# A change to a kernel

A Trainium2 kernel in Tile for eight cores. Each change is traced through the code before it is run; then its result is given, and at the end why.

## The inputs

From the reference program:

~~~python
D_MODEL = 1024
BATCH = 1
SEQ = 2048
DEPTH = 1
GRID_W = 64
CTX_LEN = 256
CHUNK = 64
GLA_HEADS = 4
GLA_DK = 64
GLA_DV = 128
GLA_GATE_RANK = 16
GLA_GATE_TAU = 16.0
RET_HEADS = 4
RET_DK = 128
RET_DV = 128
RET_GAMMA_EXP0 = 5
ROPE_BASE = 10000.0
N_EXPERTS = 16
EC_CAPACITY_FACTOR = 2
EXPERT_FF = 1408
N_ADA = 6
EPS = 1e-6
GLA_QK = GLA_HEADS * GLA_DK
GLA_V = GLA_HEADS * GLA_DV
RET_QK = RET_HEADS * RET_DK
RET_V = RET_HEADS * RET_DV
MIX_WIDTH = GLA_V + RET_V
IN_WIDTHS = (GLA_QK, GLA_QK, GLA_V, 2 * GLA_GATE_RANK, GLA_V, RET_QK, RET_QK, RET_V, RET_V)
IN_WIDTH = sum(IN_WIDTHS)
IN_SPLIT_POINTS = tuple(int(p) for p in np.cumsum(IN_WIDTHS)[:-1])
kernel_name = 'hybrid_gla_retention_ec_moe_dit_block'
F32 = jnp.float32
_drawn_inputs = setup_float32
def setup_float32(seed: int = 0) -> dict:
    key = jax.random.key(0)
    ks = jax.random.split(key, 24)
    n = lambda k, shape, s: jax.random.normal(k, shape, F32) * s
    logit0 = jnp.asarray(np.log(2.0 ** (RET_GAMMA_EXP0 + np.arange(RET_HEADS)) - 1.0), F32)
    return {
        'x': n(ks[0], (BATCH, SEQ, D_MODEL), 1.0),
        'c': n(ks[1], (BATCH, D_MODEL), 1.0),
        'ctx': n(ks[2], (BATCH, CTX_LEN, D_MODEL), 1.0),
        'c_ctx': n(ks[3], (D_MODEL,), 1.0),
        'w_ada': n(ks[4], (DEPTH, D_MODEL, N_ADA * D_MODEL), 0.02),
        'b_ada': n(ks[5], (DEPTH, N_ADA * D_MODEL), 0.02),
        'norm1_w': 1.0 + n(ks[6], (DEPTH, D_MODEL), 0.02),
        'w_in': n(ks[7], (DEPTH, D_MODEL, IN_WIDTH), D_MODEL ** -0.5),
        'gla_gate_w': n(ks[8], (DEPTH, 2, GLA_GATE_RANK, GLA_QK), GLA_GATE_RANK ** -0.5),
        'gla_gate_b': n(ks[9], (DEPTH, 2, GLA_QK), 0.1),
        'ret_decay_logit': logit0[None, None, :] + n(ks[10], (DEPTH, 2, RET_HEADS), 0.05),
        'gla_norm_w': 1.0 + n(ks[11], (DEPTH, GLA_V), 0.02),
        'ret_norm_w': 1.0 + n(ks[12], (DEPTH, RET_V), 0.02),
        'w_out': n(ks[13], (DEPTH, MIX_WIDTH, D_MODEL), MIX_WIDTH ** -0.5),
        'norm2_w': 1.0 + n(ks[14], (DEPTH, D_MODEL), 0.02),
        'w_router': n(ks[15], (DEPTH, D_MODEL, N_EXPERTS), D_MODEL ** -0.5),
        'w_exp_gate': n(ks[16], (DEPTH, N_EXPERTS, D_MODEL, EXPERT_FF), D_MODEL ** -0.5),
        'w_exp_up': n(ks[17], (DEPTH, N_EXPERTS, D_MODEL, EXPERT_FF), D_MODEL ** -0.5),
        'w_exp_down': n(ks[18], (DEPTH, N_EXPERTS, EXPERT_FF, D_MODEL), EXPERT_FF ** -0.5),
        'final_norm_w': 1.0 + n(ks[19], (D_MODEL,), 0.02),
    }
def setup_float32(seed=0):
    import zlib
    import numpy as np
    out = dict(_drawn_inputs(seed))
    spreads = {}
    factors = {'norm1_w': 4.719,
     'gla_gate_b': 5.069,
     'gla_norm_w': 8.0,
     'ret_norm_w': 8.0,
     'norm2_w': 5.996,
     'final_norm_w': 2.841}
    for name, (base, spread) in spreads.items():
        noise = np.random.default_rng([zlib.crc32(name.encode()), seed]).standard_normal(out[name].shape)
        drawn = base * np.exp(spread * noise) if base else spread * noise
        out[name] = jnp.asarray(drawn.astype(out[name].dtype))
    for name, factor in factors.items():
        out[name] = (out[name] * factor).astype(out[name].dtype)
    return out
def setup_inputs():
    return {k: jnp.asarray(v).astype(jnp.bfloat16) for k, v in setup_float32(0).items()}
~~~

## The kernel

This version passes the check below. Parts that the changes do not touch are left out, as marked.

~~~python
from contextlib import ExitStack
from itertools import chain as chain_
import ml_dtypes
import numpy as np
import concourse.bass as bass
from concourse import mybir
from concourse.kernels.custom_comms import mesh
from concourse.libnrt import CoreAddress, get_dma_mask_from_physical, logical_to_physical_core_id
BF = mybir.dt.bfloat16
F32 = mybir.dt.float32
I32 = mybir.dt.int32
AF = mybir.ActivationFunctionType
OP = mybir.AluOpType
AX = mybir.AxisListType
G8 = [list(range(8))]
ALL = ("core_a", "core_b", "hbm")
EPS = 1e-6
# ... lines 18 to 23 stand in the diff
        "w_ada": (None, None, ALL),
        "b_ada": (None, ALL),
        "w_exp_gate": (None, ALL, None, None),
        "w_exp_up": (None, ALL, None, None),
        "w_exp_down": (None, ALL, None, None),
    }
BFN = ml_dtypes.bfloat16
PA, PP = {}, {}
def _pack(parts, where):
    cols, off = [], 0
    for name, a in parts:
        if a.dtype == np.int32:
            a = np.ascontiguousarray(a).view(np.uint16).view(BFN)
        else:
            a = a.astype(BFN)
        where[name] = (off, off + a.shape[1])
        cols.append(a)
        off += a.shape[1]
    return np.ascontiguousarray(np.concatenate(cols, axis=1))
def _tables():
# ... lines 44 to 51 left out
    tok = np.arange(256).reshape(2, 128).T
    posk = np.stack([255 - tok, tok], axis=2).astype(np.float32).reshape(128, 4)
# ... lines 54 to 70 left out
    t["P"] = _pack(
        [
            ("lt", (p < q).astype(np.float32)),
            ("io256", np.broadcast_to(n[None, :], (128, 256))),
# ... lines 75 to 92 left out
    t["ident"] = np.eye(128).astype(BFN)
# ... lines 94 to 98 left out
def rank0_links(arm):
    first = arm.logical - arm.logical % 8
    phys = [logical_to_physical_core_id(first + r, 0) for r in range(8)]
    return CoreAddress.from_physical(phys[0]), [get_dma_mask_from_physical(p, phys[0]) for p in phys]
def kernel(tc, ins, outs, dump=None):
    nc = tc.nc
    T = {k: nc.inline_tensor(v, name="tab_" + k) for k, v in _tables().items()}
# ... lines 106 to 108 left out
    with ExitStack() as es:
        persist = es.enter_context(tc.sbuf_pool(name="persist", bufs=1))
        poolW = es.enter_context(tc.sbuf_pool(name="poolW", bufs=1))
        dramp = es.enter_context(tc.tile_pool(name="dramp", bufs=1, space=bass.MemoryType.DRAM))
        psR = es.enter_context(tc.psum_pool(name="psR", bufs=8))
        esA = ExitStack()
        poolA = esA.enter_context(tc.sbuf_pool(name="poolA", bufs=1))
        def rot(shape, dt=F32, name="rot"):
            return psR.tile(shape, dt, name=name, tag="rot")
        def quad(name):
            return [[rot([128, 512], F32, name) for _ in range(2)] for _ in range(2)]
        def k4t_(shape, dt, name):
            return poolA.tile(shape, dt, name=name, tag="kb4", bufs=NK4)
# ... lines 122 to 129 left out
        def bulk(out, in_, window=3):
            d = sync.dma_start(out=out, in_=in_)
            if len(chain) >= window:
                tc.add_manual_dep(d.ins, chain[-window].ins.name, SYNC, reason="bounded queue of loads")
            chain.append(d)
            return d
        def after(d, ins):
            tc.add_manual_dep(d.ins, ins.ins.name, SYNC, reason="load behind the exchange")
        identt = persist.tile([128, 128], BF, name="ident")
        ident = identt[:]
# ... lines 140 to 142 left out
        xt = persist.tile([128, 2, 1024], BF, name="xt")
        act.dma_start(out=rows[0:8, :], in_=r128(ins["c"][0, :]))
        sync.dma_start(out=ident, in_=T["ident"][:, :])
        act.dma_start(out=rows[8:16, :], in_=r128(ins["c_ctx"][:]))
        pool.dma_start(out=rows[16:22, :], in_=r128(ins["b_ada"][0, :]))
        pool.dma_start(out=rows[22:30, :], in_=r128(ins["norm1_w"][0, :]))
        bulk(xt[:], ins["x"][0].rearrange("(t p) d -> p t d", p=128))
        wada = poolW.tile([128, 8, 768], BF, name="wada", offset=57856)
        for k in range(0, 8, 4):
            bulk(wada[:, k : k + 4, :], ins["w_ada"][0, k * 128 : (k + 4) * 128, :].rearrange("(k p) n -> p k n", p=128))
        tabP = persist.tile([128, PP["posk"][1]], BF, name="tabP")
# ... lines 154 to 157 left out
        lt, io256, info, r64, ktab, posk = [tp_(n) for n in ("lt", "io256", "info", "r64", "ktab", "posk")]
        lgl = poolA.tile([128, 9], BF, name="lgl")
        sync.dma_start(out=lgl[:, 0:8], in_=ins["ret_decay_logit"][:].rearrange("o d h -> o (d h)").partition_broadcast(128).rearrange("q o c -> q (o c)"))
        sync.dma_start(out=lgl[:, 8:9], in_=ins["ret_decay_logit"][0, bass.ds(dir_s, 1), bass.ds(head_s, 1)].partition_broadcast(128).rearrange("q o c -> q (o c)"))
        wgrp = {}
        off = 0
        for a, b in ((GV, GG), (GQ, GV), (RK, RV), (RV, RG), (RQ, RK), (GG, RQ), (RG, 3616)):
            wgrp[a] = (poolW.tile([128, 8, b - a], BF, name=f"win{a}", offset=off), a, b)
            off += 16 * (b - a)
        w_in3 = ins["w_in"][0].rearrange("(k p) n -> p k n", p=128)
# ... lines 168 to 172 left out
        sync.dma_start(out=gwz[0:16, 0, :], in_=ins["gla_gate_w"][0, 0])
        sync.dma_start(out=gwz[16:32, 1, :], in_=ins["gla_gate_w"][0, 1])
        sync.dma_start(out=gwz[32:33, :, :], in_=ins["gla_gate_b"][0:1])
# ... lines 176 to 189 left out
        maskf = ta_("mask").bitcast(I32)
        sync.dma_start(out=rows2[0:8, :], in_=r128(ins["norm2_w"][0, :]))
        sync.dma_start(out=rows2[8:12, :], in_=r128(ins["gla_norm_w"][0, :]))
        sync.dma_start(out=rows2[12:16, :], in_=r128(ins["ret_norm_w"][0, :]))
        ct = k4t_([128, 2, 1024], BF, "ct")
        bulk(ct[:], ins["ctx"][0].rearrange("(t p) d -> p t d", p=128))
        wctx = poolA.tile([128, 8, 464], BF, name="wctx")
        bulk(wctx[:, :, 448:464], w_in3[:, :, bass.ds(dir_s * 16 + GZ, 16)])
        for dst, base, n in ((0, GK, 64), (64, GV, 128), (192, RK, 128), (320, RV, 128)):
            bulk(wctx[:, :, dst : dst + n], w_in3[:, :, bass.ds(head_s * n + base, n)])
        gwc = poolA.tile([17, 64], BF, name="gwc")
        sync.dma_start(out=gwc[0:16, :], in_=ins["gla_gate_w"][0, bass.ds(dir_s, 1), :, bass.ds(head_s * 64, 64)].rearrange("o r c -> (o r) c"))
        sync.dma_start(out=gwc[16:17, :], in_=ins["gla_gate_b"][0, bass.ds(dir_s, 1), bass.ds(head_s * 64, 64)])
# ... lines 203 to 209 left out
        wr = persist.tile([128, 8, 16], BF, name="wr")
        fnw = persist.tile([128, 1024], BF, name="fnw")
        pidf = persist.tile([128, 1], F32, name="pidf")
        def load_late():
            wout = poolW.tile([128, 8, 1024], BF, name="wout", offset=57856)
            bulk(wr[:], ins["w_router"][0].rearrange("(k p) e -> p k e", p=128))
            for k in range(0, 8, 2):
                bulk(wout[:, k : k + 2, :], ins["w_out"][0, k * 128 : (k + 2) * 128, :].rearrange("(k p) n -> p k n", p=128))
            bulk(fnw[:], ins["final_norm_w"][:].partition_broadcast(128))
            bulk(pidf[:], T["pid256"][bass.ds(pid_s, 1), :, :].rearrange("o p c -> (o p) c"))
            return wout
        ones = persist.tile([128, 128], BF, name="ones")
# ... lines 222 to 224 left out
        epst = persist.tile([128, 1], F32, name="epst")
# ... lines 226 to 232 left out
        esM.enter_context(tc.manual_schedule(engines={mybir.EngineType.PE, mybir.EngineType.Activation, mybir.EngineType.DVE}))
        cps = rot([128, 30], BF, "cps")
        pe.transpose(cps[:], rows[:], ident[0:30, 0:30])
        cols = persist.tile([128, 46], F32, name="cols")
# ... lines 237 to 247 left out
        def norm_a(src, name):
            ss = poolA.tile([128, 2], F32, name=name + "ss")
            xn = k4t_([128, 2, 1024], BF, name + "xn")
            for t in range(2):
                act.activation(xn[:, t, :], src[:, t, :], AF.Square, accum_out=ss[:, t : t + 1])
                rstd(ss[:, t : t + 1], 1.0 / 1024, epst[:])
            for t in range(2):
                dve.tensor_scalar_mul(xn[:, t, :], src[:, t, :], ss[:, t : t + 1])
            return xn
        def norm_b(xn):
            tps = []
            for kk in range(2):
                tp = rot([128, 4, 256], BF, "tp")
                tps.append(tp)
            for t in range(2):
                for k in range(8):
                    pe.transpose(tps[k // 4][:, k % 4, t * 128 : (t + 1) * 128], xn[:, t, k * 128 : (k + 1) * 128], ident)
            return tps
        def norm_c(tps, dstT, which, split):
            for K in range(8):
                src = tps[K // 4][:, K % 4, :]
                if split[K] == "a":
                    act.activation(dstT[:, K, :], src, AF.Identity, bias=mod[:, K, which : which + 1], scale=A1[:, K, which : which + 1])
                else:
                    dve.tensor_scalar(dstT[:, K, :], src, A1[:, K, which : which + 1], mod[:, K, which : which + 1], OP.mult, OP.add)
# ... lines 273 to 280 left out
        dve.tensor_tensor(modt[:], aps[:, :, 2:4], bc(cols[:, 16:22].unsqueeze(2), [128, 6, 2]), OP.add)
        dve.tensor_tensor(modl[:], aps[:, :, 0:2], modt[:], OP.add)
        modall = poolA.tile([128, 8, 12], F32, name="modall")
        mesh.tile_mesh_allgather_device(tc, modall[:], modl[:].rearrange("p i s -> p (i s)"), "R p f -> S p R f", replica_groups=G8)
        wout = load_late()
        def log_sigmoid(dst, src, tmp):
            act.activation(tmp, src, AF.Abs)
            act.activation(tmp, tmp, AF.Exp, scale=-1.0)
            act.activation(tmp, tmp, AF.Ln, bias=1.0)
            dve.scalar_tensor_tensor(dst, src, 0.0, tmp, OP.min, OP.subtract)
# ... lines 291 to 300 left out
        dve.scalar_tensor_tensor(A1[:], mod[:, 8:16, :], 1.0, bc(cols[:, 22:30].unsqueeze(2), [128, 8, 2]), OP.add, OP.mult)
# ... lines 302 to 324 left out
        qk = poolA.tile([128, 2, 512], BF, name="qk_", tag="qk", bufs=1)
        kr = poolA.tile([128, 2, 512], BF, name="kr", tag="kr", bufs=1)
        q1, k2, q3 = [poolA.tile([128, 2, 2, 256], BF, name=n) for n in ("q1", "k2", "q3")]
        k4 = poolA.tile([128, 2, 2, 256], BF, name="k4_", tag="k4", bufs=1)
# ... lines 329 to 333 left out
        def gla_pre(t):
            l = poolA.tile([128, 512], F32, name="la", tag="la", bufs=2)
            sp = poolA.tile([128, 512], F32, name="sp", tag="sp", bufs=2)
# ... lines 337 to 342 left out
            la.append(l)
# ... lines 344 to 348 left out
        def gla_exp(ps, sc):
            E = poolA.tile([128, 512], BF, name="E", tag="eb", bufs=4)
            act.activation(E[:], ps[:], AF.Exp, scale=sc)
            return E
        def gla_mul(eng, dst, t, lo, E):
            base = qk[:, t, lo : lo + 256].unsqueeze(1)
            eng.tensor_tensor(dst, bc(base, [128, 2, 256]), E[:].rearrange("p (d c) -> p d c", d=2), OP.mult)
        def gla_T(src, dst, eng):
            tp = rot([128, 8, 128], BF, "gtp")
            for t in range(2):
                for a in range(4):
                    pe.transpose(tp[:, a * 2 + t, :], src[t][:, a // 2, (a % 2) * 128 : (a % 2 + 1) * 128], ident)
            dv = dst[:].rearrange("p d c (t i) -> p (d c t) i", t=2)
# ... lines 362 to 365 left out
        def rope(ps, t, dst, ci):
# ... lines 367 to 371 left out
            dve.tensor_tensor(t1, psv, cosb, OP.mult)
            dve.tensor_tensor(t2, psv, sinb, OP.mult)
            dv = dst[:, t, :].rearrange("p (h c f) -> p h c f", h=4, c=2)
            pool.tensor_tensor(dv[:, :, 0, :], t1[:, :, 0, :], t2[:, :, 1, :], OP.subtract)
            pool.tensor_tensor(dv[:, :, 1, :], t2[:, :, 0, :], t1[:, :, 1, :], OP.add)
        def headT(src, dst):
            tp = rot([128, 4, 256], BF, "htp")
            for h in range(4):
                for t in range(2):
                    pe.transpose(tp[:, h, t * 128 : (t + 1) * 128], src[:, t, h * 128 : (h + 1) * 128], ident)
            act.copy(dst[:], tp[:])
        gla_pre(0)
        gla_pre(1)
        pgv.append(proj(GV, 1))
# ... lines 386 to 404 left out
        def decay_tile(h):
            e12 = poolA.tile([128, 2, 512], BF, name="e12", tag="sp", bufs=2)
# ... lines 407 to 501 left out
        ps = rot([16, 256], F32, "gzcp")
# ... lines 503 to 526 left out
        def gla_scaled(nm, src, sc, lo, eng):
            tmp[nm] = poolA.tile([128, 2, 2, 256], BF, name="t" + nm, tag="tq", bufs=3)
            for t in range(2):
                gla_mul(eng, tmp[nm][:, t], t, lo, gla_exp(src[t], sc))
# ... lines 531 to 543 left out
        for t in range(2):
            dve.tensor_scalar(kdr[:, t, :], kvc[:, t, 192:320], decc[:, t : t + 1], float(128.0 ** -0.5), OP.mult, OP.mult)
# ... lines 546 to 560 left out
        for s in range(8):
# ... lines 562 to 564 left out
            if s < 7:
                r = dir_v * (7 - 2 * s) + s
                dve.scalar_tensor_tensor(Sall[:, b : b + 1, 0:128], Sall[:, a : a + 1, 0:128], decc[:, 2:3], recv[:, bass.ds(r, 1), 0:128], OP.mult, OP.add)
                dve.scalar_tensor_tensor(Sall[:, b : b + 1, 128:256], Sall[:, a : a + 1, 128:256], Dg[:, bass.ds(r, 1)], recv[:, bass.ds(r, 1), 128:256], OP.mult, OP.add)
# ... lines 569 to 571 left out
        mesh.tile_mesh_alltoall_device(tc, rs[:], snd[:], replica_groups=G8)
# ... lines 573 to 575 left out
        qrT = poolA.tile([128, 4, 256], BF, name="qrT", tag="qk", bufs=1)
        headT(qr, qrT)
        gla_T([tmp["q3"][:, t] for t in range(2)], q3, act)
        A2c = persist.tile([128, 8], F32, name="A2c")
        dve.scalar_tensor_tensor(A2c[:], mod[:, 32:40, 0], 1.0, cols[:, 30:38], OP.add, OP.mult)
        B2c = persist.tile([128, 8], F32, name="B2c")
# ... lines 582 to 592 left out
        dve.tensor_tensor(wrf[:], wr[:], bc(A2c[:].unsqueeze(2), [128, 8, 16]), OP.mult)
        dve.tensor_copy(wrA[:, :, 0, :], wrf[:])
        dve.tensor_sub(wrA[:, :, 1, :], wrf[:], wrA[:, :, 0, :])
        P = poolA.tile([128, 2, 2, 2, 128], BF, name="P", tag="tq", bufs=3)
        for q in range(2):
            pss = []
            for d in range(2):
                ps = rot([128, 2, 2, 128], F32, "sc")
                for c in range(2):
                    for t in range(2):
                        sl = slice(t * 128, (t + 1) * 128)
                        pe.matmul(ps[:, c, t, :], k2[q * 64 : (q + 1) * 64, d, c, sl], q1[q * 64 : (q + 1) * 64, d, c, sl], start=True, stop=True)
                pss.append(ps)
# ... lines 606 to 608 left out
            dve.tensor_tensor(Pq, Pq, bc(dbl.unsqueeze(1), [128, 4, 128]), OP.mult)
# ... lines 610 to 617 left out
        g5b = persist.tile([128, 1024], F32, name="g5b")
        g2b = poolA.tile([128, 1024], BF, name="g2b", tag="sp", bufs=2)
        for v, dst in ((0, g2b), (1, g5b)):
            for half in range(2):
                ps = rot([128, 512], F32, "bps")
                for k in range(4):
                    c = v * 8 + half * 4 + k
                    for hl in range(2):
                        pe.matmul(ps[:, k * 128 : (k + 1) * 128], bc(rch[:, hl, c : c + 1], [128, 128]), ident, start=(k == 0 and hl == 0), stop=(k == 3 and hl == 1), skip_group_check=True)
                act.copy(dst[:, half * 512 : (half + 1) * 512], ps[:])
# ... lines 628 to 643 left out
        wg, wu, wd = [None, None], [None, None], [None, None]
        def load_e(dst, src, nk, step=2):
            first = None
            for a in range(0, nk, step):
                b = min(nk, a + step)
                d = bulk(dst[:, a:b, :], src[a * 128 : b * 128, :].rearrange("(k p) f -> p k f", p=128))
                first = first or d
            return first
        wg[0] = poolW.tile([128, 8, 1408], BF, name="wg0", offset=0)
        load_e(wg[0], ins["w_exp_gate"][0, 0], 8)
        wu[0] = poolW.tile([128, 8, 1408], BF, name="wu0", offset=22528)
        load_e(wu[0], ins["w_exp_up"][0, 0], 8)
# ... lines 656 to 660 left out
        for t in range(2):
            for c in range(2):
                for q in range(2):
                    rows_ = slice(q * 64, (q + 1) * 64)
                    cols_ = slice(q * 128, (q + 1) * 128)
                    for d in range(2):
# ... lines 667 to 670 left out
                        else:
                            dve.scalar_tensor_tensor(Sbd[rows_, d, c, t, cols_], rs[rows_, u, 128:256], Gd[rows_, a * 2 + d : a * 2 + d + 1], Lf[rows_, a, cols_], OP.mult, OP.add)
        for t in range(2):
            sl = slice(t * 128, (t + 1) * 128)
# ... lines 675 to 679 left out
            for h in range(4):
                for d in range(2):
                    pe.matmul(o[t][1][:, h * 128 : (h + 1) * 128], qfb[:, d, h, sl], rs[:, 2 * h + d, 0:128], start=False, stop=(h == 3 and d == 1), skip_group_check=True)
            for c in range(2):
                for d in range(2):
                    last = c == 1 and d == 1
                    pe.matmul(o[t][0][:, c * 256 : (c + 1) * 256], q3[:, d, c, sl], Sbd[:, d, c, t, :], start=False, stop=last, skip_group_check=True)
        x1 = persist.tile([128, 2, 1024], F32, name="x1")
        h2 = persist.tile([128, 2, 1024], BF, name="h2")
# ... lines 689 to 695 left out
        x1b = poolW.tile([128, 2, 1024], BF, name="x1b", offset=53248)
# ... lines 697 to 700 left out
        def hn_sq(t):
            sq = []
            for g in (1, 0):
                sq.append(poolA.tile([128, 512], F32, name="sqr", tag=("la", "tq")[t], bufs=(2, 3)[t]))
                act.activation(sq[-1][:], o[t][g][:], AF.Square)
            return sq
        def hn_sums(t, sq):
            dve.tensor_reduce(mu[:, t, :], ov_(t, 1), AX.X, OP.add)
            for g in (1, 0):
                dve.tensor_reduce(st[:, t, g * 4 : g * 4 + 4], sq[1 - g][:].rearrange("p (h f) -> p h f", h=4), AX.X, OP.add)
        def hn_stats(t):
            dve.tensor_scalar_mul(mu[:, t, :], mu[:, t, :], 1.0 / 128)
            dve.tensor_scalar(st[:, t, :], st[:, t, :], 1.0 / 128, EPS, OP.mult, OP.add)
# ... lines 714 to 716 left out
            dve.scalar_tensor_tensor(mu2[:, t, :], mu[:, t, :], -1.0, st[:, t, 4:8], OP.mult, OP.mult)
# ... lines 718 to 724 left out
        def to_feat(t, k0, split):
            tp = rot([128, 4, 128], BF, "otp")
            for k in range(4):
                pe.transpose(tp[:, k, :], on[:, t, (k0 + k) * 128 : (k0 + k + 1) * 128], ident)
            n = 4 - split
            dve.tensor_tensor(oT[:, k0 : k0 + n, t * 128 : (t + 1) * 128], tp[:, 0:n, :], bc(cols[:, 38 + k0 : 38 + k0 + n].unsqueeze(2), [128, n, 128]), OP.mult)
# ... lines 731 to 737 left out
        def apply_gla(t):
            dve.tensor_tensor(on[:, t, 0:512].rearrange("p (h f) -> p h f", h=4), ov_(t, 0), bc(st[:, t, 0:4].unsqueeze(2), [128, 4, 128]), OP.mult)
# ... lines 740 to 743 left out
        def out_half(t, k0, first):
            if first:
                pss_[t] = [rot([128, 512], F32, "wo") for _ in range(2)]
                for hf in range(2):
                    pe.matmul(pss_[t][hf][:], ident, xt[:, t, hf * 512 : (hf + 1) * 512], start=True, stop=False)
            for hf in range(2):
                for k in range(k0, k0 + 4):
                    pe.matmul(pss_[t][hf][:], oT[:, k, t * 128 : (t + 1) * 128], wout[:, k, hf * 512 : (hf + 1) * 512], start=False, stop=(not first and k == k0 + 3))
        def x1_evac(t):
# ... lines 753 to 755 left out
            if t == 0:
                for hf in range(2):
                    dve.tensor_copy(x1[:, t, hf * 512 : (hf + 1) * 512], pss[hf][:])
            for hf in range(2):
                sq = poolA.tile([128, 512], F32, name="sq2", tag="sp", bufs=2)
                act.activation(sq[:], pss[hf][:], AF.Square, accum_out=ss2[:, t, hf : hf + 1])
            dve.tensor_add(rs2[:, t : t + 1], ss2[:, t, 0:1], ss2[:, t, 1:2])
        def x1_T(t):
            tps = []
            for hf in range(2):
                tp = rot([128, 4, 128], BF, "h2tp")
                for k in range(4):
                    pe.transpose(tp[:, k, :], x1b[:, t, (hf * 4 + k) * 128 : (hf * 4 + k + 1) * 128], ident)
                tps.append(tp)
            for hf in range(2):
                dve.tensor_copy(h2T[:, hf * 4 : hf * 4 + 4, t * 128 : (t + 1) * 128], tps[hf][:])
            rstd(rs2[:, t : t + 1], 1.0 / 1024, epst[:])
        def h2_out(t):
            for hf in range(2):
                act.mul(h2[:, t, hf * 512 : (hf + 1) * 512], pss_[t][hf][:], rs2[:, t : t + 1])
            mesh.tile_mesh_allgather_device(tc, h2dv[:, :, t, :], h2[:, t, :], "R p d -> S p R d", replica_groups=G8, stream=f"h2{t}")
            if t:
                for hf in range(2):
                    act.copy(x1[:, t, hf * 512 : (hf + 1) * 512], pss_[t][hf][:])
        def router(t):
# ... lines 781 to 783 left out
            dve.scalar_tensor_tensor(lo_[:, t, 0, :], pl[:, 0:16], rs2[:, t : t + 1], cB[:], OP.mult, OP.add)
            dve.scalar_tensor_tensor(lo_[:, t, 1, :], pl[:, 16:32], rs2[:, t : t + 1], lo_[:, t, 0, :], OP.mult, OP.add)
        def softmax():
            dve.tensor_reduce(smx[:, 0, :], lo_[:, :, 1, :], AX.X, OP.max, negate=True)
            for t in range(2):
                act.activation(aff[:, t, :], lo_[:, t, 1, :], AF.Exp, bias=smx[:, 0, t : t + 1], accum_out=smx[:, 1, t : t + 1])
            dve.reciprocal(smx[:, 2, :], smx[:, 1, :])
            dve.tensor_tensor(aff[:], aff[:], bc(smx[:, 2, :].unsqueeze(2), [128, 2, 16]), OP.mult)
        dve.tensor_mul(wout[:, 3, :], wout[:, 3, :], g2b[:])
        sq0 = hn_sq(0)
        on = k4t_([128, 2, 1024], BF, "on")
# ... lines 795 to 830 left out
        affall = persist.tile([128, 8, 32], F32, name="affall")
        mesh.tile_mesh_allgather_device(tc, affall[:], aff[:].rearrange("p t e -> p (t e)"), "R p f -> S p R f", replica_groups=G8)
        h2_out(1)
        if dump:
            dump("affall", affall)
            dump("x1", x1)
            dump("h2", h2)
        esM.close()
        def evac(k, out, in_):
            if k >= 4:
                act.activation(out, in_, AF.Identity, bias=B2c[:, k : k + 1], scale=A2c[:, k : k + 1])
            else:
                dve.tensor_scalar(out, in_, A2c[:, k : k + 1], B2c[:, k : k + 1], OP.mult, OP.add)
        esA.close()
        poolB = es.enter_context(tc.sbuf_pool(name="poolB", bufs=1, reuse_waits="tile"))
        esN = ExitStack()
        esN.enter_context(tc.manual_schedule(engines={mybir.EngineType.PE, mybir.EngineType.Activation, mybir.EngineType.DVE, mybir.EngineType.SP}))
        affv = affall[:].rearrange("p r (t e) -> p e (r t)", t=2)
        infov = info.rearrange("p (e t c) -> p e t c", e=2, t=16)
        idxf = persist.tile([128, 4], F32, name="idxf")
        idx = persist.tile([128, 4], I32, name="idx")
        gate = persist.tile([128, 4], F32, name="gate")
        xe = [poolB.tile([128, 2, 1024], BF, name="xe", tag="xe", bufs=2) for _ in range(2)]
        xeT = poolB.tile([128, 8, 512], BF, name="xeT", tag="xeT", bufs=1)
        OH = poolB.tile([128, 3, 128, 16], BF, name="OH", tag="OH", bufs=1)
        zero1 = persist.tile([128, 1], F32, name="zero1")
        dve.memset(zero1[:], 0.0)
        io16 = OH[:, 2]
        pool.tensor_copy(io16, bc(io256[:, 0:128].unsqueeze(2), [128, 128, 16]))
        def topk(e):
            P_ = lambda shape, dt, name: poolB.tile(shape, dt, name=name, tag=name, bufs=2)
# ... lines 862 to 864 left out
            sel = P_([128, 6, 15], F32, "sel")
            for p in range(6):
                step = 2.0 ** (-4 * (p + 1))
                cmp = P_([128, 15, 16], BF, "cmp")
                dve.scalar_tensor_tensor(cmp[:], bc(v[:].unsqueeze(1), [128, 15, 16]), base[:], bc(ktab[:, p * 16 + 1 : (p + 1) * 16].unsqueeze(2), [128, 15, 16]), OP.subtract, OP.is_ge)
                cnt = P_([128, 15], BF, "cnt")
                with nc.allow_low_precision(reason="counts of at most 16 are exact in bf16"):
                    dve.tensor_reduce(cnt[:], cmp[:], AX.X, OP.add)
# ... lines 873 to 877 left out
                yield
                base = P_([128, 1], F32, "base")
                dve.tensor_scalar(sel[:, p, :], pc[:], 255.5, step, OP.is_ge, OP.mult)
                dve.tensor_reduce(base[:], sel[:, 0 : p + 1, :].rearrange("q a b -> q (a b)"), AX.X, OP.add)
            mk = P_([128, 2, 16], BF, "mk")
            ge = P_([128, 16], BF, "ge_")
            dve.tensor_scalar(mk[:, 0, :], v[:], base[:], 2.0 ** -24, OP.subtract, OP.is_ge)
            dve.tensor_scalar(ge[:], v[:], base[:], None, OP.is_ge)
# ... lines 886 to 888 left out
            dve.tensor_tensor_scan(inc[:].rearrange("p a b -> p (a b)"), r64[:, 0:32], mkf, 0.0, OP.mult, OP.add)
            exc = P_([128, 2, 16], BF, "exc")
            dve.tensor_sub(exc[:], inc[:], mk[:])
            tot = P_([128, 1], BF, "tot")
            dve.tensor_copy(tot[:], inc[:, 0, 15:16])
            psl = rot([128, 33], F32, "psl")
            pe.matmul(psl[:, 0:32], lt, mkf, start=True, stop=False, skip_group_check=True)
            pe.matmul(psl[:, 0:32], ones[:], exc[:].rearrange("p a b -> p (a b)"), start=False, stop=True, skip_group_check=True)
            pe.matmul(psl[:, 32:33], ones[:], tot[:], start=True, stop=True, skip_group_check=True)
            yield
            ngt = P_([128, 1], F32, "ngt")
            dve.tensor_scalar_add(ngt[:], psl[:, 32:33], 4096.0)
            sa = P_([128, 2, 16], F32, "sa")
            dve.scalar_tensor_tensor(sa[:], mk[:], -4096.0, psl[:, 0:32].rearrange("p (a b) -> p a b", a=2), OP.mult, OP.add)
            slot = P_([128, 2, 16], F32, "slot")
            dve.tensor_scalar_add(slot[:, 0, :], sa[:, 0, :], 4096.0)
            dve.scalar_tensor_tensor(slot[:, 1, :], sa[:, 1, :], ngt[:], slot[:, 0, :], OP.add, OP.min)
            upper = P_([128, 16], F32, "upper")
            dve.tensor_scalar(upper[:], slot[:, 1, :], 127.5, None, OP.is_ge)
            slotb = P_([128, 16], BF, "slotb")
# ... lines 909 to 914 stand in the diff
            yield
            pidx = rot([128, 2, 4], F32, "pidx")
            for t in range(16):
                pe.matmul(pidx[:].rearrange("p a b -> p (a b)"), OH[:, e, :, t], ih[:, t].rearrange("p a b -> p (a b)"), start=(t == 0), stop=(t == 15))
            yield
            pix = P_([128, 2, 4], F32, "pix")
            dve.tensor_copy(pix[:], pidx[:])
            sl = slice(e * 2, e * 2 + 2)
            dve.scalar_tensor_tensor(idx[:, sl], pix[:, :, 1], 128.0, pix[:, :, 0], OP.mult, OP.add)
            dve.scalar_tensor_tensor(idxf[:, sl], pix[:, :, 1], 128.0, pix[:, :, 0], OP.mult, OP.add)
            dve.tensor_add(gate[:, sl], pix[:, :, 2], pix[:, :, 3])
            for hf in range(2):
                a = e * 2 + hf
                gl[e] = pool.indirect_dma_start(out=xe[e][:, hf, :], out_offset=None, in_=h2d[:], in_offset=bass.IndirectOffsetOnAxis(ap=idx[:, a : a + 1], axis=0))
        gl = [None, None]
        def gather_T(e):
            for kk in range(2):
                tp = rot([128, 4, 256], BF, "xtp")
                for k in range(4):
                    for hf in range(2):
                        pe.transpose(tp[:, k, hf * 128 : (hf + 1) * 128], xe[e][:, hf, (kk * 4 + k) * 128 : (kk * 4 + k + 1) * 128], ident)
                for k in range(4):
                    evac(kk * 4 + k, xeT[:, kk * 4 + k, e * 256 : (e + 1) * 256], tp[:, k, :])
        for _ in topk(0):
            pass
        warm = rot([128, 512], F32, "warm")
        for _ in range(9):
            pe.matmul(warm[:], ident, wg[0][:, 0, 0:512], start=True, stop=True)
# ... lines 943 to 952 stand in the diff
        ye = [None, None]
        yall = [None, None]
        Hs = [poolB.tile([128, NF, 256], BF, name="H", tag="H", bufs=1) for _ in range(1)]
        def ffn(e, steps):
            H = Hs[0]
            pend = None
            for f in range(NF):
# ... lines 960 to 966 stand in the diff
                if pend:
# ... lines 968 to 977 stand in the diff
            dve.scalar_tensor_tensor(ye[e][:, hf, dh * 512 : (dh + 1) * 512], ps[:], gate[:, a : a + 1], g5b[:, dh * 512 : (dh + 1) * 512], OP.mult, OP.mult)
        k256 = persist.tile([128, 9], F32, name="k256")
        pool.tensor_scalar(k256[:], io256[:, 0:9], 256.0, None, OP.mult)
        tokS = persist.tile([128, 10], BF, name="tokS")
        tokR = persist.tile([128, 10], BF, name="tokR")
        tokF = persist.tile([128, 10], F32, name="tokF")
        mxc = persist.tile([128, 2], F32, name="mxc")
        own, wpos, tok = [None, None], [None, None], [None, None]
        SEL = [None, None]
# ... lines 987 to 1006 stand in the diff
            ix = idxf[:, e * 2 : e * 2 + 2]
            ge = P_([128, 2, 9], BF, "gew")
            dve.tensor_tensor(ge[:], bc(ix.unsqueeze(2), [128, 2, 9]), bc(k256[:].unsqueeze(1), [128, 2, 9]), OP.is_ge)
            ow = P_([128, 2, 8], BF, "ow")
            dve.tensor_sub(ow[:], ge[:, :, 0:8], ge[:, :, 1:9])
            own[e] = P_([128, 2], F32, "own")
            dve.tensor_reduce(own[e][:], ge[:, :, 1:8], AX.X, OP.add)
            tok[e] = P_([128, 2], BF, "tok")
            dve.scalar_tensor_tensor(tok[e][:], own[e][:], -256.0, ix, OP.mult, OP.add)
            pw = rot([128, 3, 8], F32, "pw")
            pe.matmul(pw[:, 0, :], lt, ow[:, 0, :], start=True, stop=True)
            pe.matmul(pw[:, 1, :], lt, ow[:, 1, :], start=True, stop=False)
            pe.matmul(pw[:, 1, :], ones[:], ow[:, 0, :], start=False, stop=True)
            pe.matmul(pw[:, 2, :], ones[:], ow[:, 0, :], start=True, stop=False)
            pe.matmul(pw[:, 2, :], ones[:], ow[:, 1, :], start=False, stop=True)
            yield
            prod = P_([128, 2, 8], F32, "prod")
            dve.tensor_tensor(prod[:], pw[:, 0:2, :], ow[:], OP.mult)
            wpos[e] = P_([128, 2], F32, "wpos")
            dve.tensor_reduce(wpos[e][:], prod[:], AX.X, OP.add)
# ... lines 1027 to 1035 stand in the diff
            dve.tensor_max(tokS[:, 9:10], mxc[:, 0:1], mxc[:, 1:2])
            mesh.tile_mesh_alltoall_device(tc, tokR[:], tokS[:], "R (S a) c -> S (R a) c", replica_groups=G8)
# ... lines 1038 to 1043 stand in the diff
        rcv = [poolW.tile([128, 4, 1024], BF, name=f"rcv{e}", offset=16384 * e + 8192) for e in range(2)]
        def select(e, dh):
            sl = slice(dh * 512, (dh + 1) * 512)
            for b in range(4):
                ps = rot([128, 512], F32, "sel")
                for hf in range(2):
                    pe.matmul(ps[:], SEL[e][:, hf, b, :], ye[e][:, hf, sl], start=(hf == 0), stop=(hf == 1))
                if b % 2:
                    act.copy(snd[e][:, b, sl], ps[:])
# ... lines 1053 to 1070 stand in the diff
        ffn(1, steps)
        oht_build()
        down(1, 0, 0)
        down(1, 1, 0)
        down(1, 0, 1)
        select(1, 0)
        down(1, 1, 1)
        act.preload_act_table_set("natural_log_exp_and_others")
        y = quad("y")
# ... lines 1080 to 1085 stand in the diff
            for t in range(2):
                combine(1, t, dh, False, True)
# ... lines 1088 to 1115 stand in the diff
~~~

## The check

Each version is built for the chip and then run in the instruction-level simulator with its race detector on. The run must end, and the outputs must be finite and agree with the reference within bounds. A version can fail by a data race, a semaphore race, a deadlock, NaN or inf, wrong values, a read of memory that it has not written, or a refusal by the build. The simulator fills memory that was never written with NaN and refuses most reads of bytes that still belong to an earlier tile. Tile gives a tile its slot at its first write; tiles of one tag take their slots in the order in which the code first writes them, while other ready work may be reordered; a deadlock over slots is found when the kernel is built.

## Change 1, to the kernel above

~~~diff
--- before.py
+++ after.py
@@ -18,6 +18,7 @@
 GQ, GK, GV, GZ, GG, RQ, RK, RV, RG = 0, 256, 512, 1024, 1056, 1568, 2080, 2592, 3104
 NF = 11
 NK4 = 8
+WIN, ROUNDS = 64, 4
 def input_shard_spec():
     return {
         "x": (None, ALL, None),
@@ -909,6 +910,8 @@
             dve.scalar_tensor_tensor(slotb[:], upper[:], -128.0, slot[:, 1, :], OP.mult, OP.add)
             for c in range(2):
                 dve.tensor_tensor(OH[:, e, c * 64 : (c + 1) * 64, :], io16[:, c * 64 : (c + 1) * 64, :], bc(slotb[:].unsqueeze(1), [128, 64, 16]), OP.is_equal)
+                if c == 0:
+                    yield
             ih = P_([128, 16, 2, 4], BF, "ih")
             dve.tensor_tensor(ih[:, :, 1, :], infov[:, e], bc(upper[:].unsqueeze(2), [128, 16, 4]), OP.mult)
             dve.tensor_sub(ih[:, :, 0, :], infov[:, e], ih[:, :, 1, :])
@@ -943,10 +946,10 @@
         wd[0] = poolW.tile([128, 11, 1024], BF, name="wd0", offset=45056)
         first = load_e(wd[0], ins["w_exp_down"][0, 0], NF)
         after(first, gl[0])
-        wg[1] = poolB.tile([128, 8, 1408], BF, name="wg1", tag="wg1", bufs=1)
-        load_e(wg[1], ins["w_exp_gate"][0, 1], 8)
-        wu[1] = poolB.tile([128, 8, 1408], BF, name="wu1", tag="wu1", bufs=1)
-        load_e(wu[1], ins["w_exp_up"][0, 1], 8)
+        for w_, name, src in ((wg, "wg1", "w_exp_gate"), (wu, "wu1", "w_exp_up")):
+            w_[1] = [poolB.tile([128, 4, 1408], BF, name=name, tag=name + "h" * i, bufs=1) for i in range(2)]
+            for i in range(2):
+                load_e(w_[1][i], ins[src][0, 1, i * 512 : (i + 1) * 512, :], 4)
         wd[1] = poolB.tile([128, 11, 1024], BF, name="wd1")
         load_e(wd[1], ins["w_exp_down"][0, 1], NF)
         gather_T(0)
@@ -960,7 +963,7 @@
                 ps = rot([128, 2, 256], F32, "gu")
                 for i, wt in ((0, wg[e]), (1, wu[e])):
                     for k in range(8):
-                        pe.matmul(ps[:, i, :], wt[:, k, f * 128 : (f + 1) * 128], xeT[:, k, e * 256 : (e + 1) * 256], start=(k == 0), stop=(k == 7))
+                        pe.matmul(ps[:, i, :], (wt[:, k] if e == 0 else wt[k // 4][:, k % 4])[:, f * 128 : (f + 1) * 128], xeT[:, k, e * 256 : (e + 1) * 256], start=(k == 0), stop=(k == 7))
                 next(steps, None)
                 s = poolB.tile([128, 256], F32, name="s", bufs=2)
                 act.activation(s[:], ps[:, 0, :], AF.Silu)
@@ -968,10 +971,12 @@
                     dve.tensor_mul(*pend)
                 pend = (H[:, f, :], s[:], ps[:, 1, :])
             dve.tensor_mul(*pend)
-        def down(e, hf, dh):
+        def down(e, hf, dh, steps=()):
             ps = rot([128, 512], F32, "dn")
             for f in range(NF):
                 pe.matmul(ps[:], Hs[0][:, f, hf * 128 : (hf + 1) * 128], wd[e][:, f, dh * 512 : (dh + 1) * 512], start=(f == 0), stop=(f == NF - 1))
+            for _ in steps:
+                break
             a = e * 2 + hf
             if ye[e] is None:
                 ye[e] = poolB.tile([128, 2, 1024], BF, name="ye", tag="xe", bufs=2)
@@ -987,20 +992,24 @@
         perm = lambda ap: ap.rearrange("p (s b a) -> p b s a", s=4, b=4)
         def sel_build(e):
             D = poolB.tile([128, 2, 2], F32, name="D", bufs=2)
+            sel_columns(e, D, wpos[e])
+            SEL[e] = poolW.tile([128, 2, 4, 128], BF, name="SEL", offset=36864) if e else poolB.tile([128, 2, 4, 128], BF, name="SEL")
+            sel_fill(SEL[e], D)
+        def sel_columns(e, D, w):
             ov = poolB.tile([128, 2], F32, name="ov", bufs=2)
-            dve.tensor_scalar(ov[:], wpos[e][:], 63.5, 4096.0, OP.is_ge, OP.mult)
-            dve.scalar_tensor_tensor(D[:, 0, :], own[e][:], 64.0, wpos[e][:], OP.mult, OP.add)
+            dve.tensor_scalar(ov[:], w[:], WIN - 0.5, 4096.0, OP.is_ge, OP.mult)
+            dve.scalar_tensor_tensor(D[:, 0, :], own[e][:], 64.0, w[:], OP.mult, OP.add)
             dve.tensor_add(D[:, 0, :], D[:, 0, :], ov[:])
             dve.tensor_scalar_add(D[:, 1, :], D[:, 0, :], -256.0)
-            SEL[e] = poolW.tile([128, 2, 4, 128], BF, name="SEL", offset=36864) if e else poolB.tile([128, 2, 4, 128], BF, name="SEL")
+        def sel_fill(dst, D):
             for hf in range(2):
                 for sh in range(2):
-                    dve.tensor_scalar(SEL[e][:, hf, :, sh * 64 : (sh + 1) * 64].rearrange("p b (s a) -> p b s a", s=4), perm(io256), D[:, sh, hf : hf + 1], None, OP.is_equal)
-        def tok_select(e):
+                    dve.tensor_scalar(dst[:, hf, :, sh * 64 : (sh + 1) * 64].rearrange("p b (s a) -> p b s a", s=4), perm(io256), D[:, sh, hf : hf + 1], None, OP.is_equal)
+        def tok_select(e, sel):
             ptok = rot([128, 4], F32, "ptok")
             for b in range(4):
                 for hf in range(2):
-                    pe.matmul(ptok[:, b : b + 1], SEL[e][:, hf, b, :], tok[e][:, hf : hf + 1], start=(hf == 0), stop=(hf == 1))
+                    pe.matmul(ptok[:, b : b + 1], sel[:, hf, b, :], tok[e][:, hf : hf + 1], start=(hf == 0), stop=(hf == 1))
             return ptok
         def windows(e):
             P_ = lambda shape, dt, name: poolB.tile(shape, dt, name=name, tag=name, bufs=2)
@@ -1027,9 +1036,10 @@
             dve.tensor_reduce(mxc[:, e : e + 1], pw[:, 2, :], AX.X, OP.max)
             sel_build(e)
             yield
-            ptok = tok_select(e)
+            ptok = tok_select(e, SEL[e])
             yield
             dve.tensor_copy(tokS[:, e * 4 : e * 4 + 4], ptok[:])
+        most = []
         OHT = poolW.tile([128, 8, 256], BF, name="OHT", offset=32768)
         def tok_exchange():
             dve.tensor_max(tokS[:, 8:9], mxc[:, 0:1], mxc[:, 1:2])
@@ -1038,6 +1048,12 @@
             yield
         def oht_build():
             pool.tensor_copy(tokF[:], tokR[:])
+            pmx = rot([1, 128], F32, "pmx")
+            pe.matmul(pmx[:], tokR[:, 8:9], ident, start=True, stop=True)
+            mxi = persist.tile([1, 1], I32, name="mxi")
+            dve.tensor_reduce(mxi[:], pmx[:], AX.X, OP.max)
+            E_ = mybir.EngineType
+            most.append(nc.values_load(mxi[:], engines=[E_.PE, E_.DVE, E_.Activation, E_.Pool], min_val=0, max_val=256))
             for i in range(8):
                 pool.tensor_scalar(OHT[:, i, :], io256, tokF[:, i : i + 1], None, OP.is_equal)
         snd = [poolW.tile([128, 4, 1024], BF, name=f"snd{e}", offset=16384 * e) for e in range(2)]
@@ -1053,18 +1069,49 @@
                 else:
                     dve.tensor_copy(snd[e][:, b, sl], ps[:])
             mesh.tile_mesh_alltoall_device(tc, rcv[e][:, :, sl], snd[e][:, :, sl], "R (S a) b c -> S (R a) b c", replica_groups=G8, stream=f"win{dh}")
+        def extra_round(e, k):
+            w = poolB.tile([128, 2], F32, name="wx", bufs=2)
+            lowx = poolB.tile([128, 2], F32, name="lowx", bufs=2)
+            D = poolB.tile([128, 2, 2], F32, name="D", bufs=2)
+            dve.tensor_scalar_add(w[:], wpos[e][:], -float(WIN * k))
+            dve.tensor_scalar(lowx[:], w[:], -0.5, 8192.0, OP.is_lt, OP.mult)
+            dve.tensor_add(w[:], w[:], lowx[:])
+            sel_columns(e, D, w)
+            sel = poolW.tile([128, 2, 4, 128], BF, name="selx", offset=45056)
+            sel_fill(sel, D)
+            tokx = poolB.tile([128, 2, 4], BF, name="tokx", bufs=2)
+            dve.tensor_copy(tokx[:, 0, :], tok_select(e, sel)[:])
+            mesh.tile_mesh_alltoall_device(tc, tokx[:, 1, :], tokx[:, 0, :], "R (S a) c -> S (R a) c", replica_groups=G8)
+            tokf = poolB.tile([128, 4], F32, name="tokfx", bufs=2)
+            dve.tensor_copy(tokf[:], tokx[:, 1, :])
+            oht = poolW.tile([128, 4, 256], BF, name="ohtx", offset=63488)
+            for b in range(4):
+                dve.tensor_scalar(oht[:, b, :], io256, tokf[:, b : b + 1], None, OP.is_equal)
+            sx = poolW.tile([128, 4, 1024], BF, name="sndx", offset=47104)
+            rx = poolW.tile([128, 4, 1024], BF, name="rcvx", offset=55296)
+            for b in range(4):
+                for dh in range(2):
+                    ps = rot([128, 512], F32, "selx")
+                    for hf in range(2):
+                        pe.matmul(ps[:], sel[:, hf, b, :], ye[e][:, hf, dh * 512 : (dh + 1) * 512], start=(hf == 0), stop=(hf == 1))
+                    dve.tensor_copy(sx[:, b, dh * 512 : (dh + 1) * 512], ps[:])
+            mesh.tile_mesh_alltoall_device(tc, rx[:], sx[:], "R (S a) b c -> S (R a) b c", replica_groups=G8)
+            for t in range(2):
+                for dh in range(2):
+                    sl = slice(dh * 512, (dh + 1) * 512)
+                    ps = rot([128, 512], F32, "yx")
+                    for b in range(4):
+                        pe.matmul(ps[:], oht[:, b, t * 128 : (t + 1) * 128], rx[:, b, sl], start=(b == 0), stop=(b == 3))
+                    dve.tensor_add(x1[:, t, sl], x1[:, t, sl], ps[:])
         def combine(e, t, dh, first, last):
             for b in range(4):
                 pe.matmul(y[t][dh][:], OHT[:, e * 4 + b, t * 128 : (t + 1) * 128], rcv[e][:, b, dh * 512 : (dh + 1) * 512], start=(first and b == 0), stop=(last and b == 3), skip_group_check=True)
         steps = chain_(topk(1), windows(0), windows(1), tok_exchange())
         ffn(0, steps)
-        down(0, 0, 0)
-        next(steps, None)
-        down(0, 1, 0)
-        next(steps, None)
-        down(0, 0, 1)
-        next(steps, None)
-        down(0, 1, 1)
+        down(0, 0, 0, steps)
+        down(0, 1, 0, steps)
+        down(0, 0, 1, steps)
+        down(0, 1, 1, steps)
         gather_T(1)
         select(0, 0)
         select(0, 1)
@@ -1080,6 +1127,10 @@
         for dh in range(2):
             combine(0, 0, dh, True, False)
         select(1, 1)
+        with tc.If(most[0] > WIN):
+            for e in range(2):
+                for k in range(1, ROUNDS):
+                    extra_round(e, k)
         for dh in range(2):
             combine(0, 1, dh, True, False)
         for dh in range(2):
@@ -1088,28 +1139,35 @@
         fsq = poolB.tile([128, 2, 1024], BF, name="fsq", tag="xeT", bufs=1)
         fss = persist.tile([128, 2, 3], F32, name="fss")
         outv = outs[0][0].rearrange("(r t p) d -> p r t d", r=8, p=128)
-        for dh in range(2):
-            sl = slice(dh * 512, (dh + 1) * 512)
-            for t in range(2):
-                dve.tensor_add(x1[:, t, sl], x1[:, t, sl], y[t][dh][:])
-                act.activation(fsq[:, t, sl], x1[:, t, sl], AF.Square, accum_out=fss[:, t, dh : dh + 1])
-        for t in range(2):
+        E_ = mybir.EngineType
+        for t in range(2):
+            dve.tensor_add(x1[:, t, 0:512], x1[:, t, 0:512], y[t][0][:])
+            act.activation(fsq[:, t, 0:512], x1[:, t, 0:512], AF.Square, accum_out=fss[:, t, 0:1])
+        for t in range(2):
+            dve.tensor_add(x1[:, t, 512:1024], x1[:, t, 512:1024], y[t][1][:])
+            act.activation(fsq[:, t, 512:1024], x1[:, t, 512:1024], AF.Square, accum_out=fss[:, t, 1:2])
             dve.tensor_add(fss[:, t, 2:3], fss[:, t, 0:1], fss[:, t, 1:2])
             rstd(fss[:, t, 2:3], 1.0 / 1024, epst[:])
-            fin_ = poolB.tile([128, 8, 1408], BF, name=f"fin{t}", tag=("wg1", "wu1")[t], bufs=1)
-            fin = fin_[:].rearrange("p a b -> p (a b)")[:, 0:8192].rearrange("p (a b) -> p a b", a=8)
             act.mul(fsq[:, t, 512:1024], x1[:, t, 512:1024], fss[:, t, 2:3])
-            dve.scalar_tensor_tensor(fin[:, 0, 0:512], x1[:, t, 0:512], fss[:, t, 2:3], fnw[:, 0:512], OP.mult, OP.mult)
-            dve.tensor_mul(fin[:, 0, 512:1024], fsq[:, t, 512:1024], fnw[:, 512:1024])
-            with tc.collective(replica_groups=G8, shared_outs=[fin[:, 1:8, :]], sems=1, stream=f"out{t}") as cc:
-                (got,) = cc.sems
-                for arm in tc.SwitchCoreId([mybir.EngineType.Pool, mybir.EngineType.SP], n=128):
-                    rank = arm.logical % 8
-                    root, links = rank0_links(arm)
-                    if rank:
-                        cc.remote_dma(fin[:, rank, :], fin[:, 0, :], remote_sem=got, pid=root.pnc, routing_id=root.rid, dma_engine_mask=links[rank])
-                    else:
-                        cc.wait_entry_barrier(synchronizes=[fin[:, 1:8, :]])
-                        cc.wait_inc(got, sum(m.bit_count() for m in links[1:]), acquire=[fin[:, 1:8, :]])
-                        sync.dma_start(out=outv[:, :, t, :], in_=fin)
+            fin = []
+            for dh in range(2):
+                sl = slice(dh * 512, (dh + 1) * 512)
+                f_ = poolB.tile([128, 8, 704], BF, name=f"fin{t}{dh}", tag=("wg1", "wu1")[t] + "h" * dh, bufs=1)
+                fin.append(f_[:].rearrange("p a b -> p (a b)")[:, 0:4096].rearrange("p (a b) -> p a b", a=8))
+                if dh == 0:
+                    dve.scalar_tensor_tensor(fin[0][:, 0, :], x1[:, t, sl], fss[:, t, 2:3], fnw[:, sl], OP.mult, OP.mult)
+                else:
+                    dve.tensor_mul(fin[1][:, 0, :], fsq[:, t, sl], fnw[:, sl])
+                with tc.collective(replica_groups=G8, shared_outs=[fin[dh][:, 1:8, :]], sems=1, stream=f"out{t}{dh}") as cc:
+                    (got,) = cc.sems
+                    for arm in tc.SwitchCoreId([E_.Pool, E_.SP], n=128):
+                        rank = arm.logical % 8
+                        root, links = rank0_links(arm)
+                        if rank:
+                            cc.remote_dma(fin[dh][:, rank, :], fin[dh][:, 0, :], remote_sem=got, pid=root.pnc, routing_id=root.rid, dma_engine_mask=links[rank])
+                        else:
+                            cc.wait_entry_barrier(synchronizes=[fin[dh][:, 1:8, :]])
+                            sync.dma_start(out=outv[:, 0, t, sl], in_=fin[dh][:, 0, :])
+                            cc.wait_inc(got, sum(m.bit_count() for m in links[1:]), acquire=[fin[dh][:, 1:8, :]])
+                            sync.dma_start(out=outv[:, 1:8, t, sl], in_=fin[dh][:, 1:8, :])
         esN.close()
~~~

### Trace

1. The hunks, in order.
- Constants `WIN, ROUNDS = 64, 4`.
- `topk`: a `yield` between the two halves of `OH`.
- Expert-1 gate and up weights become two half tiles each, tags `wg1`, `wg1h`, `wu1`, `wu1h`. `ffn` indexes `wt[k // 4][:, k % 4]`.
- `down` takes `steps` and advances it once, between its matmuls and the `ye` write.
- `sel_build` is split into `sel_columns` and `sel_fill`; `tok_select` takes the matrix.
- `oht_build` gains a PE matmul into `pmx`, a reduce into `mxi`, and `values_load` on PE, DVE, Activation and Pool.
- `extra_round` is new: poolW offsets 45056 to 65536, small poolB tiles, rotating PSUM tiles and two all-to-alls per round.
- A `tc.If` calls it six times.
- The final norm is reordered, and output is sent as four collectives of 512 columns.

2. Count of the generator. `topk(1)` yields 6 times in the loop, then after `psl`, at the new place, before `pidx` and after `pidx`: 10. `windows` yields 3 times each and `tok_exchange` once, so there are 17 in all. Does the gather for expert 1 still come before its readers? `ffn(0, steps)` makes 11 calls. Call 11 runs the tail of `topk(1)`, with `gl[e] = pool.indirect_dma_start`, then the first part of `windows(0)`. `gather_T(1)` is written later.

3. The other calls: 12 builds SEL[0], 13 forms its ptok, 14 copies tokS and starts `windows(1)`, 15 (the last `down`) builds SEL[1]. In `ffn(1, steps)`, call 16 forms ptok, 17 copies it and sends the exchange, 18 ends. Thus tokS is full before `tile_mesh_alltoall_device`, and tokR has a writer before `oht_build`. SEL[0] is ready before `select(0, 0)`.

4. Does `for _ in steps: break` lose or close the chain? The outer name still holds the `chain_` object, so it advances exactly once. The default `()` gives no trip. During call 12, `dn` stays live beside one or two small PSUM tiles, far from eight.

5. The tag `xe` has two slots. Their first writes are xe[0], xe[1] (call 11), ye[0] (after call 12), ye[1]. ye[0] replaces xe[0], whose transposes ended in `gather_T(0)`. ye[1] replaces xe[1] after `gather_T(1)`. No cycle appears.

6. SEL[1] occupies bytes 36864 to 38912, inside wu0 (22528 to 45056). It is first written on call 15, after `ffn(0)`. Its overlap is with finished readers, and Tile orders the write behind them.

7. The half weights: 4*1408*2 = 11264 bytes each, so two equal the old 22528. At i=1 the source covers rows 512 to 1023; `load_e(..., 4)` fills planes 0 to 3 in two loads. In `ffn(1)`, k=0 reads half 0 plane 0, k=3 half 0 plane 3, k=4 half 1 plane 0, k=7 half 1 plane 3. The sum over features is unchanged.

8. `pmx`: stationary `tokR[:, 8:9]` is [128,1], moving `ident` is [128,128], output [1,128] fp32. This is 512 bytes in one bank. All 128 columns are written before `tensor_reduce`. Operands are SBUF bf16 for PE, and VectorE may read PSUM. The reduce writes one int32 to SBUF. Is that narrowing? The output is four bytes wide and the operation is a maximum, so nothing accumulates, although the builder's own check is not printed.

9. Do all cores agree on the branch? `ones` makes the count equal over partitions, and the exchange gives each core 16 partitions from every source. The maximum therefore covers all eight cores. Counts to 256 are exact in bf16. The register load follows the reduce through `mxi`; PE meets it after its own matmul, so there is no circular wait.

10. Will the branch be taken? Each expert picks 256 of 2048 tokens, about 32 per owner; above 64 would be far out in the tail. The old code kept positions below 64 only. The false side is likely at run time, but the body must still build.

11. The body by bytes: `selx` 45056+2048 = 47104; `sndx` +8192 = 55296; `rcvx` +8192 = 63488; `ohtx` +2048 = 65536. All lie inside wd0, 45056 to 67584, last read by `down(0,1,1)`. They do not touch SEL[1], OHT or either rcv. At k=1 position 64 becomes 0; position 63 becomes -1, gains 8192, then the overflow term, and matches no column. At k=3 positions 192 to 255 map to 0 to 63. Unused columns send zero rows with token 0, adding zero.

12. PSUM in the body: only y[0][0] and y[0][1] have been written before it, because slots go at first write. Six slots rotate for ptok, `selx` and `yx`. An open y group keeps its bank to itself, so a `start=True` elsewhere cannot clear its bits.

13. Could the conditional collectives unbalance semaphores when skipped? The printed body keeps both sends and receives inside the same globally uniform branch. The mesh helper and the builder's treatment of an untaken `If` are not printed, and the Trainium skill does not say. The value is loaded on four engines without SP; no line printed in the body names `sync`. This remains an uncertainty with no fault line.

14. Final norm: `fss[:, t, 2:3]` is formed after both accumulations of that t. `fsq[:, t, 512:1024]` is rewritten by `act.mul` after its square and read by `dve.tensor_mul`. All x1 halves are updated first. Since `combine(1, t, dh, False, True)` closes each y, none is read early.

15. The fin tiles: [128,8,704] gives 5632 elements and the view takes 4096, as 8 by 512. Tags match the four weight halves, all read by the end of `ffn(1)`. Rank 0 sends `fin[dh][:, 0, :]` of [128,512] straight away; this plane is local and not in `shared_outs`. Planes 1 to 7 are read only after `wait_inc` with `acquire`, for the full sum of engine bits. The Trainium skill's DMA page says a DMA's data has landed only at its full completion count; the sum over all seven links demands that. Separate streams and semaphores keep one half's arrivals from satisfying the other's wait.

16. Weighing: no certain fault was found. The riskiest printed access is rank 0's read of remotely written fin halves, closed by `cc.wait_inc(got, sum(...), acquire=[fin[dh][:, 1:8, :]])`. The larger doubt is building and balancing collectives under `tc.If`, where a hang or a refusal would show first. The forecast is a pass.

Verdict before the run: it passes the check (chance of passing: 66 in 100).

### Result

The version deadlocked.

~~~text
concourse.bass_interp.DeadlockException: Deadlock detected!
Tile ptok_2456 (needed by I-2438, BassTileConditionalBlock from kernel.py::1130) is waiting for a slot of tag 'rot' of pool 'psR' (bufs=8); only 2 of that tag's slots are held (by y_2404, y_2405), but this control-flow block can't start until as many are free as its body uses.
If the tiles on a line above must be live at the same time, raise bufs= for their tag or give some of them another tag.
Core 0, ins I-3063, InstMatmult from kernel.py::1108 deadlocked waiting for instruction I-3058, InstMatmult from kernel.py::1104 to start in instruction I-3063
Core 0, ins I-3063, InstMatmult from kernel.py::1108 deadlocked waiting for instruction I-2438, BassTileConditionalBlock from kernel.py::1130 to start in instruction I-3063
Core 0, ins I-3064, InstMatmult from kernel.py::1108 deadlocked waiting for instruction I-3058, InstMatmult from kernel.py::1104 to start in instruction I-3064
Core 0, ins I-3064, InstMatmult from kernel.py::1108 deadlocked waiting for instruction I-3063, InstMatmult from kernel.py::1108 to start in instruction I-3064
Core 0, ins I-3065, InstMatmult from kernel.py::1108 deadlocked waiting for instruction I-3064, InstMatmult from kernel.py::1108 to start in instruction I-3065
Core 0, ins I-3067, InstMatmult from kernel.py::1108 deadlocked waiting for instruction I-3063, I
~~~

## Trying a fix

The message says the `tc.If` block, I-2438, waits for `rot` slots while y_2404 and y_2405 hold two of the eight. Those are y[0][0] and y[0][1], which `combine(0, 0, dh, True, False)` writes before the block. One `extra_round` makes 1 ptok, 8 `selx` and 4 `yx` tiles, 13 in all, and six rounds make 78, so the body rotates through all eight slots and only six are free. The two y tiles are released after `combine(1, 0, ...)` and the final adds, which come later in the manual order; the matmuls of `combine` already wait for the block. Step 12 took six rotating slots as enough. The line that set this off is the placement of `with tc.If(most[0] > WIN):`. A repair must give the block an entry point with no y written. A larger `bufs` is impossible, since PSUM has eight banks and `psR` has all of them. Moving the first `combine` loop behind the block supplies that. The message is cut after I-3067.

~~~diff
--- before.py
+++ after.py
@@ -1125,6 +1125,4 @@
         act.preload_act_table_set("natural_log_exp_and_others")
         y = quad("y")
-        for dh in range(2):
-            combine(0, 0, dh, True, False)
         select(1, 1)
         with tc.If(most[0] > WIN):
@@ -1132,4 +1130,6 @@
                 for k in range(1, ROUNDS):
                     extra_round(e, k)
+        for dh in range(2):
+            combine(0, 0, dh, True, False)
         for dh in range(2):
             combine(0, 1, dh, True, False)
~~~

At the block no earlier rotating tile has a reader that depends on it, so all eight slots come free. After it only the four y tiles are needed. The moved matmuls read OHT and rcv[0], at bytes the body does not touch, and each y still opens with its first `combine`. The remaining risk is a fault that the deadlock hid: the two exchanges per round under an untaken `tc.If`, or the four output collectives. Chance of passing: 71 in 100.

The patched version passed the check.

The run confirms that the block starts once no y tile is held; the patched version was not run on a chip. That the body takes "all eight slots" is inferred from its 78 tiles: the message shows only a need above six. The sentence that a repair "must give the block an entry point with no y written" was too strict: by the message's rule, a body that used no more than six slots of the tag could also start beside the two y tiles. Nothing printed shows whether the run took the branch, so the pass shows that the block can be scheduled, not that its body gives right values. The patch cures the fault for the check and keeps the change whole. It gives up having `combine(0, 0, ...)` ahead of `select(1, 1)`. Placing the block before `select(1, 1)` might keep that, untried.

## Why change 1 failed

An `If` is scheduled as one unit and starts only when, for a tag whose tiles in the body are all first written there (here `rot`), as many slots are free as its body uses. Straight-line code needs only one free slot at each first write.

Before the change no printed line put a `tc.If` between the first writes of `y` and the last reads. `select(1, 1)` could therefore take and release the remaining slots tile by tile while two y tiles stayed live.

On a chip. The build stops while the instructions are being ordered, so no program exists and nothing reaches a chip.

The trace in hindsight. Step 12 went wrong. It found the two y tiles held, then wrote "Six slots rotate for ptok, `selx` and `yx`", assuming that the body may take slots one at a time as straight-line code does. It never asked what the block needs before it starts.

Step 13 looked at the block for semaphore balance and for the engines that load its condition, not for slots. Step 16 then named the remote `fin` halves as the riskiest access and expected any hang or refusal from the collectives under `tc.If`. The patched version keeps those collectives and passes, so the deciding place was the tiles that live across the block. Step 14's "All x1 halves are updated first" holds only for the `t` being sent: `x1[:, 1, 512:1024]` is updated after the sends of t = 0. Those sends do not read it, so this did no harm. The yield count of 17, the byte offsets and the window arithmetic recount correctly.

To carry over. When a change adds a `tc.If` around code that allocates tiles, count per tag the slots held by tiles written before it and read after it, and compare what remains with what the body's own tiles use as a whole, not one tile at a time. The need is never more than the tag's slots: the body here makes 78 `rot` tiles and still starts with `bufs=8`.
